# A change to a kernel

A Trainium2 kernel in raw Bass. Each change is traced through the code before it is run; then its result is given, and at the end why.

## The inputs

From the reference program:

~~~python
D_MODEL = 1024
BATCH = 1
SEQ = 256
DEPTH = 2
N_A_LAYERS = DEPTH // 2
N_B_LAYERS = DEPTH - N_A_LAYERS
A_HEADS = 8
A_DK = 128
A_DV = 128
A_KEY_W = A_HEADS * A_DK
A_VAL_W = A_HEADS * A_DV
A_CONV_CH = 2 * A_KEY_W + A_VAL_W
A_IN_W = A_CONV_CH + A_VAL_W + 2 * A_HEADS
CONV_W = 4
CHUNK = 64
B_HEADS = 8
B_DH = 128
B_W = B_HEADS * B_DH
MOBA_BLOCK = 256
MOBA_TOPK = 3
Q_SUB = 32
N_BUCKETS = 32
MAX_DIST = 2048
EPS = 1e-6
N_MIXERS = 2
RET_HEADS = 4
RET_QK_DIM = D_MODEL // RET_HEADS
RET_V_DIM = 2 * D_MODEL // RET_HEADS
RET_QK_WIDTH = RET_HEADS * RET_QK_DIM
RET_WIDTH = RET_HEADS * RET_V_DIM
ROPE_BASE = 10000.0
ATT_HEADS = 16
ATT_HEAD_DIM = 2 * D_MODEL // ATT_HEADS
ATT_WIDTH = ATT_HEADS * ATT_HEAD_DIM
LEFT_CHUNKS = 8
BAND = (LEFT_CHUNKS + 1) * CHUNK
MAX_REL = 2 * CHUNK
N_RET_LAYERS = (DEPTH + 1) // 2
N_ATT_LAYERS = DEPTH // 2
_drawn_inputs = setup_inputs
def setup_inputs(seed=0):
    out = dict(first_inputs(seed))
    for name, value in second_inputs(seed + 1).items():
        if name != "x":
            out[name + "_2"] = value
    return out
def setup_inputs(seed=0):
    import zlib
    import numpy as np
    out = dict(_drawn_inputs(seed))
    spreads = {}
    factors = {'a_norm_g': 4.999,
     'a_out_norm_g': 8.0,
     'kv_norm_g': 8.0,
     'b_norm_g': 8.0,
     'rel_bias': 2.736,
     'final_norm_g': 4.723,
     'att_q_g_2': 7.877,
     'att_k_g_2': 7.725}
    for name, (base, spread) in spreads.items():
        noise = np.random.default_rng([zlib.crc32(name.encode()), seed]).standard_normal(out[name].shape)
        drawn = base * np.exp(spread * noise) if base else spread * noise
        out[name] = jnp.asarray(drawn.astype(out[name].dtype))
    for name, factor in factors.items():
        out[name] = (out[name] * factor).astype(out[name].dtype)
    return out
~~~

## The kernel

This version passes the check below. Parts that the changes do not touch are left out, as marked.

~~~python
import numpy as np
import concourse.bass as bass
from concourse import mybir
from contextlib import ExitStack
P = 128
S = 256
D = 1024
KT = D // P
HEADS = 8
DH = 128
EPS = 1e-6
F32 = mybir.dt.float32
F32R = mybir.dt.float32r
I32 = mybir.dt.int32
U8 = mybir.dt.uint8
ALU = mybir.AluOpType
ACT = mybir.ActivationFunctionType
AX = mybir.AxisListType
NEG = -1e30
COLS = {}
_at = 0
for _name, _n in (("a_norm", 8), ("kv_norm", 8), ("b_norm", 8), ("final_norm", 8), ("norm2", 16), ("ret_gn", 16),
# ... lines 23 to 26 left out
N_COLS = _at
C_IDENT, C_CAUSAL, C_STRICT, C_ONEHOT, N_CONST = 0, 128, 256, 384, 640
LEVELS = 7
N_CHUNKS = 112
RAW = 3
UNITS = 4
ADA_UNITS = 48
JOB_OUT_A, JOB_B, JOB_OUT_B, JOB_C, JOB_OUT_C, JOB_D, JOB_OUT_D, N_JOBS = 16, 20, 36, 40, 64, 68, 100, 104
def chunks_of(job):
    if job < JOB_OUT_C:
        return [job]
    if job < JOB_D:
        return [JOB_OUT_C + 2 * (job - JOB_OUT_C) + h for h in range(2)]
    if job < JOB_OUT_D:
        return [job + 4]
    return [JOB_OUT_D + 4 + 2 * (job - JOB_OUT_D) + h for h in range(2)]
def two_blocks(nc, x_in, wts, ada_w, cols_in, const_in, lmask_in, w_ab, rel_b, rel_d, dtab, pos, out,
               scr_b, scr_d):
    ctx = ExitStack()
    with ctx:
        def sb(name, shape, dt=F32):
            return ctx.enter_context(nc.sbuf_tensor(name, shape, dt))
        def sem(name):
            return ctx.enter_context(nc.semaphore(name))
# ... lines 51 to 53 left out
        hhi = sb("hhi", [P, KT, S], F32R)
        hlo = sb("hlo", [P, KT, S], F32R)
# ... lines 56 to 71 left out
        def col(name, k=0):
            return cols[:, COLS[name] + k:COLS[name] + k + 1]
        def A(at, *shape, parts=P):
            n = int(np.prod(shape))
            v = ar[0:parts, at:at + n]
            if len(shape) == 2:
                v = v.rearrange("p (a b) -> p a b", a=shape[0])
            if len(shape) == 3:
                v = v.rearrange("p (a b c) -> p a b c", a=shape[0], b=shape[1])
            return v
# ... lines 82 to 104 left out
        bias_at = 0
# ... lines 106 to 126 left out
        ps = [ctx.enter_context(nc.psum_tensor(f"ps{i}", [P, 512], F32)) for i in range(8)]
        pj = [ps[0], ps[1]]
        ssb = ps[2]
        def v2(b, w=S):
            return b[:, :].rearrange("p (a b) -> p a b", b=w)
        def group_banks(g):
            return (ps[0], ps[1], ps[7], ps[2]) if g % 2 else (ps[3], ps[4], ps[5], ps[6])
# ... lines 134 to 194 left out
        ada_step_sem = sem("ada_step")
        mod_ok_sem = sem("mod_ok")
        sc_ok_sem = sem("sc_ok")
        m_ok_sem = sem("m_ok")
# ... lines 199 to 223 left out
        def _(sp):
            sp.dma_start(x[:, 0:4, :], x_in[:, 0:4, :]).then_inc(x_in_sem, 16)
            sp.dma_start(x[:, 4:8, :], x_in[:, 4:8, :]).then_inc(x_in_sem, 16)
            sp.dma_start(cols[:, :], cols_in).then_inc(cols_in_sem, 16)
            for c in range(N_CHUNKS):
                if c >= RAW:
                    sp.wait_ge(lo_ok_sem, max(2 * (c - RAW) + 2, 0))
                sp.dma_start(raw[:, c % RAW, :, :].rearrange("p a b -> p (a b)"), wts[c]).then_inc(raw_in[c % RAW], 16)
                if c == 0:
                    sp.dma_start(cst[:, :], const_in).then_inc(const_in_sem, 16)
                    sp.dma_start(A(6144, 8, 16), w_ab).then_inc(ab_in_sem, 16)
                    sp.dma_start(mask_in, lmask_in).then_inc(lmask_in_sem, 16)
                    sp.dma_start(A(8192, 8, parts=32), rel_b).then_inc(rel_in_sem, 16)
                for u in range(ADA_UNITS):
                    if c == (JOB_B + 1 + 3 * u // 4 if u < 24 else JOB_C + 1 + (u - 24)):
                        if u < 2:
                            sp.wait_ge(o_split_sem, 4)
                        else:
                            sp.wait_ge(ada_mul_sem, u - 1)
                        sp.dma_start(ring[:, u % 2, :, :].rearrange("p a b -> p (a b)"), ada_w[u]).then_inc(ada_in[u % 2], 16)
                if c == JOB_C:
                    sp.wait_ge(t_soft_sem, 8)
                    sp.dma_start(posi[:, :], pos.partition_broadcast(P)).then_inc(pos_in_sem, 16)
                    sp.dma_start(dmat[:, :, :], dtab).then_inc(dtab_in_sem, 16)
            for b in range(2):
                sp.wait_ge(bank_free[b], N_JOBS // 2)
            sp.dma_start(out, x[:, :, :]).then_inc(out_ok_sem, 16)
            sp.wait_ge(out_ok_sem, 16)
        @block.gpsimd
        def _(pool):
            pool.memset(ones[:, :], 1.0).then_inc(ones_ok_sem, 1)
            pool.memset(epsc[:, 0:1], EPS).then_inc(ones_ok_sem, 1)
            pool.memset(epsc[:, 1:2], 1.0).then_inc(ones_ok_sem, 1)
            pool.memset(pre[:, :, 0:3], 0.0).then_inc(ones_ok_sem, 1)
            pool.memset(fb[0:8, 256:512], NEG).then_inc(ones_ok_sem, 1)
            pool.memset(rt16[:, 3, :], 1.0).then_inc(ones_ok_sem, 1)
            pool.wait_ge(lmask_in_sem, 16)
            for lv in range(LEVELS):
                pool.tensor_copy(lmask[:, lv, :].rearrange("p (a b) -> p a b", a=4),
                                 mask_in[:, 64 * lv:64 * lv + 64].unsqueeze(1).to_broadcast([P, 4, 64])).then_inc(mask_ok_sem, 1)
            pool.wait_ge(const_in_sem, 16)
            pool.wait_ge(conv_ok_sem, 24)
            pool.tensor_copy(tt[:, :, :], ident.unsqueeze(1).to_broadcast([P, 16, P])).then_inc(tt_ok_sem, 1)
            def ada_unit(u):
                b = ring[:, u % 2, :, :]
                pool.wait_ge(ada_in[u % 2], 16 * (u // 2 + 1))
                pool.tensor_tensor(b, b, sil[:, :].unsqueeze(2).to_broadcast([P, KT, P]), ALU.mult).then_inc(ada_step_sem, 1)
                pool.wait_ge(ada_step_sem, 3 * u + 1)
                pool.tensor_tensor(b[:, 0:4, :], b[:, 0:4, :], b[:, 4:8, :], ALU.add).then_inc(ada_step_sem, 1)
                pool.wait_ge(ada_step_sem, 3 * u + 2)
                pool.tensor_tensor(b[:, 0:2, :], b[:, 0:2, :], b[:, 2:4, :], ALU.add).then_inc(ada_step_sem, 1)
                pool.wait_ge(ada_step_sem, 3 * u + 3)
                if u >= 6:
                    pool.wait_ge(ada_used_sem, u - 5)
                pool.tensor_tensor(ada_sum[:, u % 6, :], b[:, 0, :], b[:, 1, :], ALU.add).then_inc(ada_mul_sem, 1)
            pool.wait_ge(bias_sb_sem, 1)
            pool.dma_start(scr_b.rearrange("p h t -> h p t"), fb[0:8, :].unsqueeze(1).to_broadcast([8, P, 512])).then_inc(scr_out_sem, 16)
            pool.wait_ge(scr_out_sem, 16)
            pool.wait_ge(o_split_sem, 4)
            bias_b = A(bias_at, 8, 384)
            pool.dma_start(bias_b[:, :, 0:256], bass.AP(scr_b.tensor, 127, [[8 * 512 - 1, P], [512, 8], [1, 256]])).then_inc(bias_ok_sem, 16)
            pool.dma_start(bias_b[:, :, 256:384], bass.AP(scr_b.tensor, 255, [[8 * 512 - 1, P], [512, 8], [1, 128]])).then_inc(bias_ok_sem, 16)
            pool.wait_ge(sil_ok_sem, 1)
            for u in range(24):
                ada_unit(u)
            pool.wait_ge(bias_sb_sem, 1)
            pool.dma_start(fb[:, 127:384], rel_d).then_inc(rel_d_in_sem, 16)
            pool.wait_ge(rel_d_in_sem, 16)
            pool.tensor_scalar(fb[:, 0:127], fb[:, 127:254], 0.0, fb[:, 127:128], ALU.mult, ALU.add).then_inc(boot_sem, 1)
            pool.tensor_scalar(fb[:, 384:512], fb[:, 255:383], 0.0, fb[:, 383:384], ALU.mult, ALU.add).then_inc(boot_sem, 1)
            pool.wait_ge(boot_sem, 2)
            pool.dma_start(scr_d.rearrange("p h t -> h p t"), fb[:, :].unsqueeze(1).to_broadcast([16, P, 512])).then_inc(scr_out_sem, 16)
            pool.wait_ge(scr_out_sem, 32)
            for u in range(24, ADA_UNITS):
                ada_unit(u)
            pool.wait_ge(o_split_sem, 12)
            bias_d = A(bias_at, 16, 384)
            for h0 in range(0, 16, 8):
                pool.dma_start(bias_d[:, h0:h0 + 8, 0:256], bass.AP(scr_d.tensor, 127 + 512 * h0, [[16 * 512 - 1, P], [512, 8], [1, 256]])).then_inc(bias_ok_sem, 16)
                pool.dma_start(bias_d[:, h0:h0 + 8, 256:384], bass.AP(scr_d.tensor, 255 + 512 * h0, [[16 * 512 - 1, P], [512, 8], [1, 128]])).then_inc(bias_ok_sem, 16)
            pool.wait_ge(bias_ok_sem, 32 + 64)
            pool.memset(bias_d[0:64, :, 192:256], NEG).then_inc(boot_sem, 1)
            pool.memset(bias_d[0:64, :, 320:384], NEG).then_inc(boot_sem, 1)
        @block.tensor
        def _(pe):
            own_ss = [0]
            def mm(o, l, r, start, stop, skip=True):
                return pe.matmul(o, l, r, start=start, stop=stop, skip_group_check=skip)
            def job(J, form, hi, lo, ready=None):
                bank = v2(pj[J % 2])
                pe.wait_ge(bank_free[J % 2], J // 2)
                cs = chunks_of(J)
                for n, c in enumerate(cs):
                    for half in range(2):
                        unit = 2 * c + half
                        pe.wait_ge(lo_ok_sem, unit + 1)
                        for kk in range(4):
                            k = 4 * half + kk
                            kx = 8 * n + k
                            if ready is not None and k % 2 == 0 and n == 0:
                                pe.wait_ge(h_ok_sem, ready + k // 2 + 1)
                            for t in range(2):
                                w = slice(t * P, t * P + P)
                                for a, (ws, hs) in enumerate(((whi, hi), (whi, lo), (wlo, hi))):
                                    first = n == 0 and k == 0 and t == 0 and a == 0
                                    last = n == len(cs) - 1 and k == KT - 1 and a == 2
                                    if form == "T":
                                        m = mm(bank[:, t, :], ws[:, unit % UNITS, kk, w], hs[:, kx, :], first, last)
                                    else:
                                        m = mm(bank[:, t, :], hs[:, kx, w], ws[:, unit % UNITS, kk, :], first, last)
                        m.then_inc(w_units_sem, 1)
            def sums(src, n, width, cnt_sem, cnt):
                pe.wait_ge(ss_read_sem, own_ss[0])
                for t in range(n):
                    if cnt_sem is not None:
                        pe.wait_ge(cnt_sem, cnt(t))
                    m = mm(ssb[:, 0:width], ones[:, :], src(t), t == 0, t == n - 1)
                m.then_inc(ss_ok_sem, 1)
                own_ss[0] += 1
            def ada(n):
                pe.wait_ge(mod_ok_sem, n)
                for u in range(6 * n, 6 * n + 6):
                    pe.wait_ge(ada_mul_sem, u + 1)
                    mm(ps[7][:, u % 6:u % 6 + 1], ada_sum[:, u % 6, :], ones[:, 0:1], True, True).then_inc(ada_used_sem, 1)
            pe.wait_ge(ones_ok_sem, 6)
            sums(lambda t: xsq_a[:, t, :], 8, S, sq_ok_sem, lambda t: t // 2 + 1)
            pe.wait_ge(const_in_sem, 16)
            def turn_values(i):
                pe.wait_ge(vsil_ok_sem, i + 1)
                pe.wait_ge(vb_ok_sem, i)
                for n in range(4):
                    m = pe.transpose(ps[3][:, n * P:n * P + P], vsil[:, n // 2, (n % 2) * P:(n % 2) * P + P], ident)
                m.then_inc(vT_ok_sem, 1)
            def key_sums(i):
                sums(lambda t: sq_a[:, 2:4, :], 1, 512, qk_sq_sem, lambda t: 2 * i + 2)
            for i in range(4):
                job(3 * i, "T", hhi, hlo, ready=0 if i == 0 else None)
                if i:
                    key_sums(i - 1)
# ... lines 363 to 368 left out
                if i:
                    turn_values(i - 1)
                job(3 * i + 1, "T", hhi, hlo)
                if i == 0:
                    pe.wait_ge(ab_in_sem, 16)
# ... lines 374 to 376 left out
                    pe.wait_ge(rel_in_sem, 16)
                    mm(ps[4][0:8, 0:S], A(8192, 8, parts=32), onehot, True, True).then_inc(bias_ps_sem, 1)
                job(3 * i + 2, "T", hhi, hlo)
                sums(lambda t: sq_a[:, 0:2, :], 1, 512, qk_sq_sem, lambda t: 2 * i + 1)
            job(12, "T", hhi, hlo)
            key_sums(3)
            turn_values(3)
            z_step = [0]
            def z_part():
# ... lines 386 to 393 left out
                for t in range(2):
                    for a, (ws, hs) in enumerate(((whi, hhi), (whi, hlo), (wlo, hhi))):
                        m = mm(v2(pj[J % 2])[:, t, :], ws[:, unit % UNITS, kk, t * P:t * P + P], hs[:, k, :],
                               k == 0 and t == 0 and a == 0, k == KT - 1 and a == 2)
# ... lines 398 to 400 left out
            def keys_turned(c, b0, b1):
                for h in range(8):
                    m = pe.transpose((b0 if h < 4 else b1)[:, (h % 4) * P:(h % 4) * P + P], kh[:, h, c * P:c * P + P], ident)
                m.then_inc(kT_ok_sem, 1)
# ... lines 405 to 431 left out
            for lv in range(LEVELS):
                n = 1 << lv
                for g in range(4):
# ... lines 435 to 437 left out
                    for m4 in range(4):
                        blk = 4 * g + m4
                        T = tt[:, blk, :].rearrange("p (a two b) -> p a two b", two=2, b=n)[:, :, 0, :]
# ... lines 441 to 462 left out
            for g in range(2):
                for n in range(4):
                    h = 4 * g + n
                    m = mm(ps[2 + g][:, n * P:n * P + P], uu[:, h, :], vb[:, h, :], True, True)
                m.then_inc(un_ok_sem, 1)
            for g in range(2):
                for n in range(4):
                    h = 4 * g + n
                    m = mm(ps[4 + g][:, n * P:n * P + P], kbe[:, h, :], uu[:, 8 + h, :], True, True)
                m.then_inc(wt_ok_sem, 1)
            for g in range(2):
                pe.wait_ge(vn_ok_sem, g + 1)
                for n in range(4):
                    h = 4 * g + n
                    m = mm(ps[6 + g][:, n * P:n * P + P], kdec[:, h, :], vn0[:, h, :], True, True)
                m.then_inc(st_ok_sem, 1)
            for g in range(2):
                pe.wait_ge(stv_sem, g + 1)
                pe.wait_ge(wv_sem, g + 1)
                for n in range(4):
                    h = 4 * g + n
                    mm(ps[2 + g][:, n * P:n * P + P], uu[:, 8 + h, :], vb[:, 8 + h, :], n == 0, False)
                    m = mm(ps[2 + g][:, n * P:n * P + P], wt_[:, h, :], st1[:, h, :], False, n == 3)
                m.then_inc(vn1_ok_sem, 1)
            pe.wait_ge(egb_sem, 2)
            for i in range(4):
# ... lines 489 to 491 left out
                for n in range(2):
                    h = 2 * i + n
                    mm(b[:, n * S:n * S + P], vn0[:, h, :], qkd[:, h, :], n == 0, False)
                    mm(b[:, n * S + P:n * S + S], st1[:, h, :], qh[:, h, P:S], False, False)
                    m = mm(b[:, n * S + P:n * S + S], vn1[:, h, :], qkd[:, 8 + h, :], False, n == 1)
                m.then_inc(o_ok_sem, 1)
                sums(lambda t: osq[:, 2 * (i % 2):2 * (i % 2) + 2, :], 1, 512, o_sq_sem, lambda t: i + 1)
            pe.wait_ge(o_split_sem, 4)
            for J in range(JOB_OUT_A, JOB_B):
                job(J, "T", ohi, olo)
            def x_sums(n):
                sums(lambda t: xsq[:, t, :], 8, S, sq_ok_sem, lambda t: 4 * n + t // 2 + 1)
            def attend(J0, pairs, soft0, o0, h_q, h_kv, normed, ready, extra):
                def turn(i):
                    pe.wait_ge(p_soft_sem, soft0 + i + 1)
                    for hh in range(2):
                        pe.wait_ge(pT_v_sem, 2 * (soft0 + i) + hh)
                        for a, c0 in enumerate((256, 0, 128)):
                            m = pe.transpose(ps[5][:, a * P:a * P + P], ts[:, hh, c0:c0 + P], ident)
                        m.then_inc(pT_ok_sem, 1)
                def mix(i):
                    pe.wait_ge(pT_v_sem, 2 * (soft0 + i) + 2)
                    Jv = J0 + 4 * i + 3
                    pe.wait_ge(bank_free[Jv % 2], Jv // 2 + 1)
                    pe.wait_ge(o_split_sem, o0 + i)
                    for hh in range(2):
                        mm(ps[6][:, hh * S:hh * S + S], vs[:, 0, hh * P:hh * P + P], pt[:, hh, 0:256], hh == 0, False)
                        m = mm(ps[6][:, hh * S + P:hh * S + S], vs[:, 1, hh * P:hh * P + P], pt[:, hh, 256:384], False, hh == 1)
                    m.then_inc(o_ok_sem, 1)
                for i in range(pairs):
                    J = J0 + 4 * i
                    job(J, "T", *h_q, ready=ready[0] if i == 0 else None)
                    job(J + 1, "T", *h_kv, ready=ready[1] if i == 0 else None)
                    if i:
                        turn(i - 1)
                    extra(i, 0)
                    if normed:
                        sums(lambda t: sqb[:, 0:2, :], 1, 512, qk_sq_sem, lambda t: 8 + 2 * i + 1)
                    job(J + 2, "T", *h_q)
                    if i:
                        mix(i - 1)
                    extra(i, 1)
                    if normed:
                        sums(lambda t: sqb[:, 2:4, :], 1, 512, qk_sq_sem, lambda t: 8 + 2 * i + 2)
                    job(J + 3, "S", *h_kv)
                    if normed:
                        pe.wait_ge(qk_ok_sem, 8 + 2 * i + 2)
                    else:
                        for b in range(2):
                            pe.wait_ge(bank_free[b], J // 2 + 1)
                    pe.wait_ge(t_soft_sem, 2 * (soft0 + i))
                    for hh in range(2):
                        mm(ps[3 + hh][:, 0:256], qn[:, hh, P:S], kn[:, hh, :], True, False)
                        m = mm(ps[3 + hh][:, 256:384], qn[:, hh, 0:P], kn[:, hh, 0:P], False, True)
                        m.then_inc(s_ok_sem, 1)
                turn(pairs - 1)
                mix(pairs - 1)
            x_sums(1)
            def ada_b(i, part):
                if part and i:
                    ada(i - 1)
            attend(JOB_B, 4, 0, 4, (ohi[:, 8:16, :], olo[:, 8:16, :]), (hhi, hlo), False, (4, 8), ada_b)
            pe.wait_ge(o_split_sem, 8)
            for J in range(JOB_OUT_B, JOB_C):
                job(J, "T", ohi, olo)
            x_sums(2)
            ada(3)
            x_sums(3)
            def mix_c(h):
                for Jv in (JOB_C + 6 * h + 4, JOB_C + 6 * h + 5):
                    pe.wait_ge(bank_free[Jv % 2], Jv // 2 + 1)
                pe.wait_ge(sd_ok_sem, h + 1)
                pe.wait_ge(o_split_sem, 8 + h)
                for t in range(4):
                    b = ps[3 + t // 2]
                    c0 = (t % 2) * S
                    mm(b[:, c0:c0 + S], vs[:, 0, t * P:t * P + P], sd[:, 0:256], t % 2 == 0, False)
                    m = mm(b[:, c0 + P:c0 + S], vs[:, 1, t * P:t * P + P], sd[:, 256:384], False, t % 2 == 1)
                m.then_inc(o_ok_sem, 1)
            def sums_c(h):
                sums(lambda t: sq4[:, t, :], 4, S, o_sq_sem, lambda t: 4 + h + 1)
            for h in range(4):
                J = JOB_C + 6 * h
                job(J, "T", hhi, hlo, ready=12 if h == 0 else None)
                if h:
                    mix_c(h - 1)
                job(J + 1, "T", hhi, hlo)
                job(J + 2, "T", hhi, hlo)
                if h:
                    sums_c(h - 1)
                    ada(3 + h)
                pe.wait_ge(rope_ok_sem, 2 * h + 2)
                pe.wait_ge(sd_ok_sem, h)
                for kt in range(2):
                    mm(ps[5][:, 0:256], kn[:, kt, 0:P], qn[:, kt, :], kt == 0, False)
                    m = mm(ps[5][:, 256:384], kn[:, kt, P:S], qn[:, kt, P:S], False, kt == 1)
                m.then_inc(sc_ok_sem, 1)
                job(J + 3, "T", hhi, hlo)
                job(J + 4, "S", hhi, hlo)
                job(J + 5, "S", hhi, hlo)
            mix_c(3)
            sums_c(3)
            ada(7)
            pe.wait_ge(o_split_sem, 12)
            for J in range(JOB_OUT_C, JOB_D):
                job(J, "T", ohi, olo)
            x_sums(4)
            attend(JOB_D, 8, 4, 12, (hhi, hlo), (hhi, hlo), True, (16, 16), lambda i, p: None)
            pe.wait_ge(o_split_sem, 20)
            for J in range(JOB_OUT_D, N_JOBS):
                job(J, "T", ohi, olo)
        @block.scalar
        def _(act):
            ss_n = [0]
            def ln_exp_set():
                act.add_instruction(mybir.InstLoadActFuncSet(name=nc.get_next_instruction_name(), act_func_set_id=6, ins=[], outs=[]))
            def high(c):
                if c >= N_CHUNKS:
                    return
                for half in range(2):
                    unit = 2 * c + half
                    act.wait_ge(raw_in[c % RAW], 16 * (c // RAW + 1))
                    act.wait_ge(w_units_sem, max(unit + 1 - UNITS, 0))
                    act.wait_ge(lo_ok_sem, max(unit + 1 - UNITS, 0))
                    act.activation(whi[:, unit % UNITS, :, :], raw[:, c % RAW, 4 * half:4 * half + 4, :], ACT.Copy).then_inc(hi_ok_sem, 1)
            def at_job(J):
                for c in chunks_of(J):
                    high(c + 1)
                act.wait_ge(w_units_sem, 2 * chunks_of(J)[-1] + 2)
            def bank(J):
                return v2(pj[J % 2])
            def bank_taken(e, J):
                e.wait_ge(bank_free[J % 2], J // 2 + 1)
            def rsqrt(dst, width, scale):
                ss_n[0] += 1
                act.wait_ge(ss_ok_sem, ss_n[0])
                act.activation(dst, ssb[:, 0:width] if len(dst.shape) == 2 else v2(ssb), ACT.Ln, scale=scale, bias=epsc[:, 0:1]).then_inc(ss_read_sem, 1)
                act.wait_ge(ss_read_sem, ss_n[0])
                act.activation(dst, dst, ACT.Exp, scale=-0.5).then_inc(rs_ok_sem, 1)
            def split_h(prep, src, dst):
                for t in range(4):
                    act.wait_ge(hf_ok_sem, 8 * prep + 2 * t + 2)
                    act.activation(dst[:, 2 * t:2 * t + 2, :], src[:, 2 * t:2 * t + 2, :], ACT.Copy).then_inc(hh_ok_sem, 1)
            def square_x(J0):
                for n in range(4):
                    J = J0 + n
                    for c in chunks_of(J):
                        high(c + 1)
                    bank_taken(act, J)
                    act.activation(xsq[:, 2 * n:2 * n + 2, :], x[:, 2 * n:2 * n + 2, :], ACT.Square).then_inc(sq_ok_sem, 1)
# ... lines 642 to 647 left out
            high(0)
            split_h(0, hf_a, hhi)
            act.wait_ge(cols_in_sem, 16)
            act.activation(sil[:, :], cols[:, COLS["cond"]:COLS["cond"] + KT], ACT.Silu).then_inc(sil_ok_sem, 1)
            for i in range(4):
                for k in range(3):
                    J = 3 * i + k
                    at_job(J)
                    act.wait_ge(conv_ok_sem, max(6 * (i - 1) + 2 * k + 2, 0))
                    act.activation(pre[:, 2 * k:2 * k + 2, 3:259], bank(J), ACT.Copy).then_inc(bank_free[J % 2], 1)
                    if k == 0 and i:
                        rsqrt(rs_a[:, 2:4, :], 512, 1.0)
                    if k:
# ... lines 661 to 695 left out
            def gate_z(J):
                i = J - 12
                act.wait_ge(w_units_sem, 2 * J + 2)
                act.activation(zt[:, 2 * i:2 * i + 2, :], bank(J), ACT.Silu).then_inc(bank_free[J % 2], 1)
# ... lines 700 to 727 left out
            def attend(J0, pairs, soft0, v0, normed):
                def soft(i):
                    si = soft0 + i
                    for hh in range(2):
                        act.wait_ge(m_ok_sem, 2 * si + hh + 1)
                        for a, (c0, c1) in enumerate(((0, 256), (256, 384))):
                            k = 2 * hh + a
                            m = act.activation(ts[:, hh, c0:c1], ts[:, hh, c0:c1], ACT.Exp, bias=sm[:, 0, k:k + 1], accum_out=sm[:, 1, k:k + 1])
                        m.then_inc(e_soft_sem, 1)
                def turned(i):
                    for hh in range(2):
                        act.wait_ge(pT_ok_sem, 2 * (soft0 + i) + hh + 1)
                        act.activation(pt[:, hh, :], ps[5][:, 0:384], ACT.Copy).then_inc(pT_v_sem, 1)
                def split_c(J):
                    for c in chunks_of(J):
                        high(c + 1)
                for i in range(pairs):
                    J = J0 + 4 * i
                    split_c(J)
                    if i:
                        if normed:
                            ln_exp_set()
                        soft(i - 1)
                    for k, (raw_, to) in enumerate(((qraw, qn), (kraw, kn))):
                        if k:
                            split_c(J + 1)
                        act.wait_ge(w_units_sem, 2 * chunks_of(J + k)[-1] + 2)
                        if normed:
                            act.activation(sqb[:, 2 * k:2 * k + 2, :], bank(J + k), ACT.Square).then_inc(qk_sq_sem, 1)
                            act.wait_ge(qk_ok_sem, max(8 + 2 * (i - 1) + k + 1, 0))
                            act.activation(raw_[:, :, :], bank(J + k), ACT.Copy).then_inc(bank_free[(J + k) % 2], 1)
                        else:
                            act.wait_ge(s_ok_sem, 2 * (soft0 + i))
                            act.activation(to[:, :, :], bank(J + k), ACT.Copy).then_inc(bank_free[(J + k) % 2], 1)
                    if i:
                        turned(i - 1)
                    if normed:
                        if i == 0:
                            ln_exp_set()
                        rsqrt(rsb[:, 0:2, :], 512, 1.0 / DH)
                    split_c(J + 2)
                    split_c(J + 3)
                    if normed:
                        rsqrt(rsb[:, 2:4, :], 512, 1.0 / DH)
                    act.wait_ge(w_units_sem, 2 * chunks_of(J + 2)[-1] + 2)
                    act.activation(zs[:, 2 * (i % 2):2 * (i % 2) + 2, :], bank(J + 2), ACT.Silu).then_inc(bank_free[J % 2], 1)
                    act.wait_ge(w_units_sem, 2 * chunks_of(J + 3)[-1] + 2)
                    act.wait_ge(o_ok_sem, v0 + i)
                    act.activation(vs[:, :, 0:256], bank(J + 3), ACT.Copy).then_inc(bank_free[(J + 3) % 2], 1)
                ln_exp_set()
                soft(pairs - 1)
                turned(pairs - 1)
# ... lines 780 to 795 left out
            for h in range(5):
                J = JOB_C + 6 * h
# ... lines 798 to 829 left out
        def _(dve):
            steps = [0]
            def own(ins):
                steps[0] += 1
                ins.then_inc(dve_own_sem, 1)
            rs_n = [0]
            def low(c):
                if c >= N_CHUNKS:
                    return
                for half in range(2):
                    unit = 2 * c + half
                    dve.wait_ge(hi_ok_sem, unit + 1)
                    dve.tensor_tensor(wlo[:, unit % UNITS, :, :], raw[:, c % RAW, 4 * half:4 * half + 4, :],
                                      whi[:, unit % UNITS, :, :].bitcast(F32), ALU.subtract).then_inc(lo_ok_sem, 1)
            def lows(J):
                for c in chunks_of(J):
                    low(c + 1)
            def sums_done(J):
                dve.wait_ge(w_units_sem, 2 * chunks_of(J)[-1] + 2)
            def bank(J):
                return v2(pj[J % 2])
            def next_rs():
                rs_n[0] += 1
                dve.wait_ge(rs_ok_sem, rs_n[0])
            def wide(v, n):
                return v.unsqueeze(1).to_broadcast([P, n, v.shape[-1]])
            def prepare(prep, gain, shift, f, rs, hi, lo):
                def lo_part(p):
                    dve.wait_ge(hh_ok_sem, 4 * prep + p + 1)
                    r = slice(2 * p, 2 * p + 2)
                    dve.tensor_tensor(lo[:, r, :], f[:, r, :], hi[:, r, :].bitcast(F32), ALU.subtract).then_inc(h_ok_sem, 1)
                dve.wait_ge(h_ok_sem, 4 * prep)
                for t in range(KT):
                    m = dve.scalar_tensor_tensor(out=f[:, t, :], in0=x[:, t, :], scalar=gain(t), in1=rs, op0=ALU.mult, op1=ALU.mult)
                    if shift is not None:
                        own(m)
                        dve.wait_ge(dve_own_sem, steps[0])
                        m = dve.tensor_scalar(f[:, t, :], f[:, t, :], shift(t), None, ALU.add)
                    m.then_inc(hf_ok_sem, 1)
                    if t >= 3 and t % 2:
                        lo_part(t // 2 - 1)
                lo_part(3)
            def split_o(src, tile, n):
                dve.wait_ge(dve_own_sem, steps[0])
                r = slice(tile, tile + n)
                own(dve.tensor_copy(ohi[:, r, :], src))
                dve.wait_ge(dve_own_sem, steps[0])
                return dve.tensor_tensor(olo[:, r, :], src, ohi[:, r, :].bitcast(F32), ALU.subtract)
# ... lines 878 to 881 left out
            def conv(i, k, dst):
                dve.wait_ge(qk_ok_sem, max(2 * i - 1 if k == 0 else 2 * i, 0))
                for t in range(2):
                    tile = 8 * k + 2 * i + t
                    u = pre[:, 2 * k + t, :]
                    own(dve.tensor_scalar(dst[:, t, :], u[:, 3:259], col("conv", 4 * tile + 3), None, ALU.mult))
                    for j in (2, 1, 0):
                        dve.wait_ge(dve_own_sem, steps[0])
                        m = dve.scalar_tensor_tensor(out=dst[:, t, :], in0=u[:, j:j + S], scalar=col("conv", 4 * tile + j), in1=dst[:, t, :], op0=ALU.mult, op1=ALU.add)
                        if j:
                            own(m)
                    m.then_inc(conv_ok_sem, 1)
            def take_mod(i):
                dve.wait_ge(ada_used_sem, 6 * i + 6)
                a0 = COLS["ada_b"] + 6 * i
                dve.tensor_tensor(mod[:, 6 * i:6 * i + 6], ps[7][:, 0:6], cols[:, a0:a0 + 6], ALU.add).then_inc(mod_ok_sem, 1)
            def take_values(i):
                dve.wait_ge(vT_ok_sem, i + 1)
                for n in range(4):
                    h, c = 2 * i + n // 2, n % 2
                    m = dve.tensor_scalar(vb[:, 8 * c + h, :], ps[3][:, n * P:n * P + P], hc[:, 1, 8 * c + h:8 * c + h + 1], None, ALU.mult)
                m.then_inc(vb_ok_sem, 1)
            def l2_normalised(i, n):
                to, sc = ((qh, DH ** -0.5), (kh, 1.0))[n]
                next_rs()
                dve.scalar_tensor_tensor(out=to[:, 2 * i:2 * i + 2, :], in0=raw_a[:, 2 * n:2 * n + 2, :], scalar=sc, in1=rs_a[:, 2 * n:2 * n + 2, :], op0=ALU.mult, op1=ALU.mult).then_inc(qk_ok_sem, 1)
            dve.wait_ge(ones_ok_sem, 6)
            for i in range(4):
                for k in range(3):
                    J = 3 * i + k
# ... lines 912 to 949 left out
            def keys_by_position(c, to, w, b0, b1):
                dve.wait_ge(kT_ok_sem, 2 - c)
                for h in range(8):
                    m = dve.tensor_scalar(to[:, h, :], (b0 if h < 4 else b1)[:, (h % 4) * P:(h % 4) * P + P], w[:, h:h + 1], None, ALU.mult)
                m.then_inc(kcol_ok_sem, 1)
# ... lines 955 to 987 left out
            for lv in range(LEVELS):
# ... lines 989 to 991 left out
                for g in range(4):
                    dve.wait_ge(tp_ok_sem, 4 * lv + g + 1)
                    T = tt[:, 4 * g:4 * g + 4, :].rearrange("p g c -> p (g c)").rearrange("p (a two b) -> p a two b", two=2, b=n)[:, :, 0, :]
# ... lines 995 to 1006 left out
            def add_x(J0, gate=None):
                for n in range(4):
                    J = J0 + n
                    lows(J)
                    sums_done(J)
                    if gate is None:
                        dve.tensor_tensor(x[:, 2 * n:2 * n + 2, :], bank(J), x[:, 2 * n:2 * n + 2, :], ALU.add).then_inc(bank_free[J % 2], 1)
                    else:
                        for t in range(2):
                            k = 2 * n + t
                            m = dve.scalar_tensor_tensor(out=x[:, k, :], in0=bank(J)[:, t, :], scalar=mod[:, gate + k:gate + k + 1], in1=x[:, k, :], op0=ALU.mult, op1=ALU.add)
                        m.then_inc(bank_free[J % 2], 1)
            def attend(J0, pairs, soft0, bias, normed, modded):
                def scores_in(i):
                    si = soft0 + i
                    for hh in range(2):
                        dve.wait_ge(s_ok_sem, 2 * si + hh + 1)
                        dve.wait_ge(pT_ok_sem, max(2 * si + hh - 1, 0))
                        own_ts = dve.scalar_tensor_tensor(out=ts[:, hh, :], in0=ps[3 + hh][:, 0:384], scalar=DH ** -0.5, in1=bias[:, 2 * i + hh, :], op0=ALU.mult, op1=ALU.add)
                        own_ts.then_inc(t_soft_sem, 1)
                        dve.wait_ge(t_soft_sem, 2 * si + hh + 1)
                        for a, (c0, c1) in enumerate(((0, 256), (256, 384))):
                            m = dve.tensor_reduce(sm[:, 0, 2 * hh + a:2 * hh + a + 1], ts[:, hh, c0:c1], AX.X, ALU.max, negate=True)
                        m.then_inc(m_ok_sem, 1)
                def scale_p(i):
                    for hh in range(2):
                        dve.wait_ge(e_soft_sem, 2 * (soft0 + i) + hh + 1)
                        dve.wait_ge(p_soft_sem, soft0 + i)
                        own(dve.reciprocal(sm[:, 2, 2 * hh:2 * hh + 2], sm[:, 1, 2 * hh:2 * hh + 2]))
                        dve.wait_ge(dve_own_sem, steps[0])
                        for a, (c0, c1) in enumerate(((0, 256), (256, 384))):
                            m = dve.tensor_scalar(ts[:, hh, c0:c1], ts[:, hh, c0:c1], sm[:, 2, 2 * hh + a:2 * hh + a + 1], None, ALU.mult)
                    m.then_inc(p_soft_sem, 1)
                def finish(i):
                    dve.wait_ge(o_ok_sem, soft_o + i + 1)
                    dve.wait_ge(o_split_sem, soft_o + i)
                    dve.wait_ge(bank_free[J0 % 2], (J0 + 4 * i + 2) // 2 + 1)
                    own(dve.tensor_tensor(of[:, :, :], v2(ps[6]), zs[:, 2 * (i % 2):2 * (i % 2) + 2, :], ALU.mult))
                    split_o(of[:, :, :], 2 * i, 2).then_inc(o_split_sem, 1)
                soft_o = 4 if not normed else 12
                for i in range(pairs):
                    J = J0 + 4 * i
                    lows(J)
                    if i:
                        scores_in(i - 1)
                        scale_p(i - 1)
                    lows(J + 1)
                    lows(J + 2)
                    if normed:
                        next_rs()
                        dve.wait_ge(s_ok_sem, 2 * (soft0 + i))
                        dve.scalar_tensor_tensor(out=qn[:, :, :], in0=qraw[:, :, :], scalar=col("att_q"), in1=rsb[:, 0:2, :], op0=ALU.mult, op1=ALU.mult).then_inc(qk_ok_sem, 1)
                    lows(J + 3)
                    if normed:
                        next_rs()
                        dve.scalar_tensor_tensor(out=kn[:, :, :], in0=kraw[:, :, :], scalar=col("att_k"), in1=rsb[:, 2:4, :], op0=ALU.mult, op1=ALU.mult).then_inc(qk_ok_sem, 1)
                    if i:
                        finish(i - 1)
                    if modded and i:
                        take_mod(i - 1)
                scores_in(pairs - 1)
                scale_p(pairs - 1)
                finish(pairs - 1)
            add_x(JOB_OUT_A)
            next_rs()
            prepare(1, lambda t: col("b_norm", t), None, hf, rsb[:, 0, :], ohi[:, 8:16, :], olo[:, 8:16, :])
            prepare(2, lambda t: col("kv_norm", t), None, hf, rsb[:, 0, :], hhi, hlo)
            dve.wait_ge(bias_ok_sem, 32)
            attend(JOB_B, 4, 0, A(bias_at, 8, 384), False, True)
            add_x(JOB_OUT_B)
            next_rs()
            for t in range(KT):
                m = dve.scalar_tensor_tensor(out=x[:, t, :], in0=x[:, t, :], scalar=col("final_norm", t), in1=rsb[:, 0, :], op0=ALU.mult, op1=ALU.mult)
                if t % 2:
                    m.then_inc(xn_ok_sem, 1)
            take_mod(3)
            dve.wait_ge(mod_ok_sem, 4)
            def scaled_gain(l):
                own(dve.scalar_tensor_tensor(out=gsc[:, 8 * l:8 * l + 8], in0=mod[:, 24 * l + 8:24 * l + 16], scalar=1.0, in1=cols[:, COLS["norm2"] + 8 * l:COLS["norm2"] + 8 * l + 8], op0=ALU.add, op1=ALU.mult))
            scaled_gain(0)
            dve.wait_ge(dve_own_sem, steps[0])
            dve.wait_ge(pos_in_sem, 16)
            own(dve.tensor_copy(ang, posi))
            dve.wait_ge(dve_own_sem, steps[0])
            own(dve.tensor_scalar(ang, ang, col("inv_freq"), None, ALU.mult))
            dve.wait_ge(dve_own_sem, steps[0])
            own(dve.tensor_scalar(tr1, ang, float(1.0 / (2 * np.pi)), 12582912.0, ALU.mult, ALU.add))
            dve.wait_ge(dve_own_sem, steps[0])
            own(dve.tensor_scalar(tr1, tr1, 12582912.0, None, ALU.subtract))
            two_pi = 2 * np.pi
            c1 = 6.28125
# ... lines 1098 to 1104 left out
            own(dve.tensor_scalar(tr1, ang, lim, -lim, ALU.min, ALU.max))
            own(dve.tensor_scalar(ang, ang, float(np.pi / 2), None, ALU.add))
            dve.wait_ge(dve_own_sem, steps[0])
            own(dve.tensor_scalar(tr2, ang, float(np.pi), -two_pi, ALU.is_gt, ALU.mult))
# ... lines 1109 to 1112 left out
            next_rs()
            prepare(3, lambda t: gsc[:, t:t + 1], lambda t: mod[:, t:t + 1], hf, rsb[:, 0, :], hhi, hlo)
            dve.wait_ge(fin_rope_sem, 2)
            dve.wait_ge(dtab_in_sem, 16)
            def finish_c(h):
                next_rs()
                dve.wait_ge(o_split_sem, 8 + h)
                for b in range(2):
                    if b:
                        dve.wait_ge(dve_own_sem, steps[0])
                    own(dve.tensor_tensor(of[:, :, :], v2(ps[3 + b]), wide(rsb[:, 0, :], 2), ALU.mult))
                    dve.wait_ge(dve_own_sem, steps[0])
                    for t in range(2):
                        k = 2 * b + t
                        own(dve.scalar_tensor_tensor(out=of[:, t, :], in0=of[:, t, :], scalar=col("ret_gn", 4 * h + k), in1=zs_c[:, 4 * (h % 2) + k, :], op0=ALU.mult, op1=ALU.mult))
                    m = split_o(of[:, :, :], 4 * h + 2 * b, 2)
                    if b == 0:
                        own(m)
                m.then_inc(o_split_sem, 1)
            for h in range(4):
                J = JOB_C + 6 * h
# ... lines 1134 to 1143 left out
                    dve.tensor_tensor(to[:, 1, :], rt2[:, 0, :], rt1[:, 1, :], ALU.add).then_inc(rope_ok_sem, 1)
                lows(J + 2)
                lows(J + 3)
                dve.wait_ge(sc_ok_sem, h + 1)
                dve.wait_ge(o_ok_sem, 8 + h)
                dve.tensor_tensor(sd, ps[5][:, 0:384], dmat[:, h, :], ALU.mult).then_inc(sd_ok_sem, 1)
                lows(J + 4)
                if h:
                    finish_c(h - 1)
                    take_mod(3 + h)
                lows(J + 5)
            finish_c(3)
            take_mod(7)
            dve.wait_ge(mod_ok_sem, 8)
            add_x(JOB_OUT_C, gate=16)
            scaled_gain(1)
            dve.wait_ge(dve_own_sem, steps[0])
            next_rs()
            prepare(4, lambda t: gsc[:, 8 + t:9 + t], lambda t: mod[:, 24 + t:25 + t], hf, rsb[:, 0, :], hhi, hlo)
            dve.wait_ge(bias_ok_sem, 96)
            dve.wait_ge(boot_sem, 4)
            attend(JOB_D, 8, 4, A(bias_at, 16, 384), True, False)
            add_x(JOB_OUT_D, gate=40)
def shape_tables():
    import math
    cst = np.zeros((P, N_CONST), np.float32)
    cst[:, C_IDENT:C_IDENT + P] = np.eye(P)
    j, i = np.arange(P)[:, None], np.arange(P)[None, :]
    cst[:, C_CAUSAL:C_CAUSAL + P] = np.where(i >= j, 0, NEG)
    cst[:, C_STRICT:C_STRICT + P] = np.where(i > j, -1, 0)
    n = np.arange(S)
    nf = np.maximum(n, 1).astype(np.float32)
    large = 16 + (np.log(nf / np.float32(16)) / np.float32(math.log(2048 / 16)) * np.float32(16)).astype(np.int32)
    bucket = np.where(n < 16, n, np.minimum(large, 31))
    for t in range(S):
        cst[bucket[S - 1 - t], C_ONEHOT + t] = 1
    lmask = np.zeros((P, LEVELS, 64), np.int32)
    for lv in range(LEVELS):
        w = 1 << lv
        left = [c for c in range(P) if (c // w) % 2 == 0]
        for k, c in enumerate(left):
            lmask[c // (2 * w) * 2 * w + w:c // (2 * w) * 2 * w + 2 * w, lv, k] = 1
    dtab = np.zeros((P, 4, 384), np.float32)
    lg = np.log(1.0 - 2.0 ** (-5.0 - np.arange(4, dtype=np.float64)))
    jj, ii = np.arange(S)[:, None], np.arange(S)[None, :]
    for h in range(4):
        full = np.where(jj // 64 <= ii // 64, np.exp(lg[h] * np.abs(ii - jj)), 0) / 16
        dtab[:, h, 0:256] = full[0:P]
        dtab[:, h, 256:384] = full[P:, P:]
    inv = (1.0 / (np.float32(10000.0) ** (np.arange(0, 256, 2, dtype=np.float32) / np.float32(256)))).astype(np.float32)
    return cst, lmask.reshape(P, LEVELS * 64), dtab, inv
def laid_out(z):
    def split(w, rows0, cols0):
        return w[rows0:rows0 + D, cols0:cols0 + 256].reshape(KT, P, 256).transpose(1, 0, 2).reshape(P, KT * 256)
# ... lines 1198 to 1224 left out
    for n in range(4):
        for hf in range(2):
            chunks.append(split(z["att_w_out_2"][0], D * hf, 256 * n))
    ada = []
    for l in range(2):
        for u in range(24):
            ada.append(z["ada_w_2"][l][:, 128 * u:128 * u + 128].reshape(KT, P, 128).transpose(1, 0, 2).reshape(P, KT * 128))
    def down(v):
        return v.reshape(-1, P).T
# ... lines 1234 to 1238 left out
    cols = np.concatenate([down(z["a_norm_g"][0]), down(z["kv_norm_g"]), down(z["b_norm_g"][0]), down(z["final_norm_g"]),
                           down(z["norm_g_2"].reshape(-1)), down(z["ret_gn_g_2"][0]), down(z["att_q_g_2"][0]),
                           down(z["att_k_g_2"][0]), down(z["a_out_norm_g"][0]), conv, down(z["c_2"][0]),
                           down(z["ada_b_2"].reshape(-1)), rows, inv[:, None]], axis=1)
    return {
        "x_t": z["x"][0].T.reshape(KT, P, S).transpose(1, 0, 2),
        "weights": np.stack(chunks),
        "ada": np.stack(ada),
        "cols": cols,
        "consts": cst,
# ... lines 1249 to 1255 left out
def kernel(**inputs):
# ... lines 1257 to 1261 left out
    aps = [nc.dram_tensor(k, v.shape, mybir.dt.from_np(v.dtype), kind="ExternalInput").ap() for k, v in arrays.items()]
    out = nc.dram_tensor("out_t", (P, KT, S), F32, kind="ExternalOutput").ap()
    scr_b = nc.dram_tensor("bias_rows_b", (P, 8, 512), F32, kind="Internal").ap()
    scr_d = nc.dram_tensor("bias_rows_d", (P, 16, 512), F32, kind="Internal").ap()
# ... lines 1266 to 1271 left out
~~~

## The check

Each version is built for the chip and then run in the instruction-level simulator with its race detector on. The run must end, and the outputs must be finite and agree with the reference within bounds. A version can fail by a data race, a semaphore race, a deadlock, NaN or inf, wrong values, a read of memory that it has not written, or a refusal by the build. The simulator fills memory that was never written with NaN and refuses most reads of bytes that still belong to an earlier tile.

## Change 1, to the kernel above

~~~diff
--- before.py
+++ after.py
@@ -235,7 +235,7 @@
                     sp.dma_start(mask_in, lmask_in).then_inc(lmask_in_sem, 16)
                     sp.dma_start(A(8192, 8, parts=32), rel_b).then_inc(rel_in_sem, 16)
                 for u in range(ADA_UNITS):
-                    if c == (JOB_B + 1 + 3 * u // 4 if u < 24 else JOB_C + 1 + (u - 24)):
+                    if c == (JOB_B + 1 + u if u < 18 else JOB_C + (u - 18) if u < 42 else 76 + 2 * (u - 42)):
                         if u < 2:
                             sp.wait_ge(o_split_sem, 4)
                         else:
@@ -284,7 +284,7 @@
             pool.dma_start(bias_b[:, :, 0:256], bass.AP(scr_b.tensor, 127, [[8 * 512 - 1, P], [512, 8], [1, 256]])).then_inc(bias_ok_sem, 16)
             pool.dma_start(bias_b[:, :, 256:384], bass.AP(scr_b.tensor, 255, [[8 * 512 - 1, P], [512, 8], [1, 128]])).then_inc(bias_ok_sem, 16)
             pool.wait_ge(sil_ok_sem, 1)
-            for u in range(24):
+            for u in range(18):
                 ada_unit(u)
             pool.wait_ge(bias_sb_sem, 1)
             pool.dma_start(fb[:, 127:384], rel_d).then_inc(rel_d_in_sem, 16)
@@ -294,7 +294,7 @@
             pool.wait_ge(boot_sem, 2)
             pool.dma_start(scr_d.rearrange("p h t -> h p t"), fb[:, :].unsqueeze(1).to_broadcast([16, P, 512])).then_inc(scr_out_sem, 16)
             pool.wait_ge(scr_out_sem, 32)
-            for u in range(24, ADA_UNITS):
+            for u in range(18, 42):
                 ada_unit(u)
             pool.wait_ge(o_split_sem, 12)
             bias_d = A(bias_at, 16, 384)
@@ -304,6 +304,8 @@
             pool.wait_ge(bias_ok_sem, 32 + 64)
             pool.memset(bias_d[0:64, :, 192:256], NEG).then_inc(boot_sem, 1)
             pool.memset(bias_d[0:64, :, 320:384], NEG).then_inc(boot_sem, 1)
+            for u in range(42, ADA_UNITS):
+                ada_unit(u)
         @block.tensor
         def _(pe):
             own_ss = [0]
@@ -548,14 +550,14 @@
                 mix(pairs - 1)
             x_sums(1)
             def ada_b(i, part):
-                if part and i:
-                    ada(i - 1)
+                if part and i > 1:
+                    ada(i - 2)
             attend(JOB_B, 4, 0, 4, (ohi[:, 8:16, :], olo[:, 8:16, :]), (hhi, hlo), False, (4, 8), ada_b)
             pe.wait_ge(o_split_sem, 8)
             for J in range(JOB_OUT_B, JOB_C):
                 job(J, "T", ohi, olo)
             x_sums(2)
-            ada(3)
+            ada(2)
             x_sums(3)
             def mix_c(h):
                 for Jv in (JOB_C + 6 * h + 4, JOB_C + 6 * h + 5):
@@ -579,7 +581,7 @@
                 job(J + 2, "T", hhi, hlo)
                 if h:
                     sums_c(h - 1)
-                    ada(3 + h)
+                    ada(2 + h)
                 pe.wait_ge(rope_ok_sem, 2 * h + 2)
                 pe.wait_ge(sd_ok_sem, h)
                 for kt in range(2):
@@ -591,12 +593,15 @@
                 job(J + 5, "S", hhi, hlo)
             mix_c(3)
             sums_c(3)
-            ada(7)
+            ada(6)
             pe.wait_ge(o_split_sem, 12)
             for J in range(JOB_OUT_C, JOB_D):
                 job(J, "T", ohi, olo)
             x_sums(4)
-            attend(JOB_D, 8, 4, 12, (hhi, hlo), (hhi, hlo), True, (16, 16), lambda i, p: None)
+            def ada_d(i, part):
+                if part and i == 6:
+                    ada(7)
+            attend(JOB_D, 8, 4, 12, (hhi, hlo), (hhi, hlo), True, (16, 16), ada_d)
             pe.wait_ge(o_split_sem, 20)
             for J in range(JOB_OUT_D, N_JOBS):
                 job(J, "T", ohi, olo)
@@ -1062,8 +1067,8 @@
                         dve.scalar_tensor_tensor(out=kn[:, :, :], in0=kraw[:, :, :], scalar=col("att_k"), in1=rsb[:, 2:4, :], op0=ALU.mult, op1=ALU.mult).then_inc(qk_ok_sem, 1)
                     if i:
                         finish(i - 1)
-                    if modded and i:
-                        take_mod(i - 1)
+                    if i in modded:
+                        take_mod(modded[i])
                 scores_in(pairs - 1)
                 scale_p(pairs - 1)
                 finish(pairs - 1)
@@ -1072,15 +1077,15 @@
             prepare(1, lambda t: col("b_norm", t), None, hf, rsb[:, 0, :], ohi[:, 8:16, :], olo[:, 8:16, :])
             prepare(2, lambda t: col("kv_norm", t), None, hf, rsb[:, 0, :], hhi, hlo)
             dve.wait_ge(bias_ok_sem, 32)
-            attend(JOB_B, 4, 0, A(bias_at, 8, 384), False, True)
+            attend(JOB_B, 4, 0, A(bias_at, 8, 384), False, {2: 0, 3: 1})
             add_x(JOB_OUT_B)
             next_rs()
             for t in range(KT):
                 m = dve.scalar_tensor_tensor(out=x[:, t, :], in0=x[:, t, :], scalar=col("final_norm", t), in1=rsb[:, 0, :], op0=ALU.mult, op1=ALU.mult)
                 if t % 2:
                     m.then_inc(xn_ok_sem, 1)
-            take_mod(3)
-            dve.wait_ge(mod_ok_sem, 4)
+            take_mod(2)
+            dve.wait_ge(mod_ok_sem, 3)
             def scaled_gain(l):
                 own(dve.scalar_tensor_tensor(out=gsc[:, 8 * l:8 * l + 8], in0=mod[:, 24 * l + 8:24 * l + 16], scalar=1.0, in1=cols[:, COLS["norm2"] + 8 * l:COLS["norm2"] + 8 * l + 8], op0=ALU.add, op1=ALU.mult))
             scaled_gain(0)
@@ -1150,11 +1155,11 @@
                 lows(J + 4)
                 if h:
                     finish_c(h - 1)
-                    take_mod(3 + h)
+                    take_mod(2 + h)
                 lows(J + 5)
             finish_c(3)
-            take_mod(7)
-            dve.wait_ge(mod_ok_sem, 8)
+            take_mod(6)
+            dve.wait_ge(mod_ok_sem, 7)
             add_x(JOB_OUT_C, gate=16)
             scaled_gain(1)
             dve.wait_ge(dve_own_sem, steps[0])
@@ -1162,7 +1167,8 @@
             prepare(4, lambda t: gsc[:, 8 + t:9 + t], lambda t: mod[:, 24 + t:25 + t], hf, rsb[:, 0, :], hhi, hlo)
             dve.wait_ge(bias_ok_sem, 96)
             dve.wait_ge(boot_sem, 4)
-            attend(JOB_D, 8, 4, A(bias_at, 16, 384), True, False)
+            attend(JOB_D, 8, 4, A(bias_at, 16, 384), True, {6: 7})
+            dve.wait_ge(mod_ok_sem, 8)
             add_x(JOB_OUT_D, gate=40)
 def shape_tables():
     import math
~~~

### Trace

1. The diff, hunk by hunk.
- SP: the chunk `c` after which `ada_w[u]` is loaded into `ring[:, u % 2]` moves; waits on `o_split_sem` and `ada_mul_sem` keep their values.
- Pool: first `ada_unit` batch is 0..17.
- Pool: second batch is 18..41.
- Pool: new third batch 42..47, after the `bias_d` memsets.
- PE: `ada_b` runs `ada(0)` at i=2, `ada(1)` at i=3.
- PE: `ada(2)` before `x_sums(3)`; `ada(2 + h)` in the C loop; `ada(6)` after `sums_c(3)`.
- PE: new `ada(7)` at pair 6 of the D attention, writing `ps[7][:, 0:6]`.
- DVE: `take_mod` follows a dictionary; B uses `{2: 0, 3: 1}`.
- DVE: `take_mod(2)` then `mod_ok_sem` 3, before `scaled_gain(0)`.
- DVE: `take_mod(2 + h)`; `take_mod(6)` then `mod_ok_sem` 7.
- DVE: D uses `{6: 7}`; new wait `mod_ok_sem` 8 before `add_x(JOB_OUT_D, gate=40)`.

2. Load schedule. u=0..17 load at c=21..38, u=18..41 at c=40..63, u=42..47 at c=76, 78, ..., 86. Each unit meets exactly one c below 112, in rising u. The pool order stays 0..47, so `ada_in`, `ada_step_sem` (3u+1..3u+3) and `ada_mul_sem` count as before.

3. Columns of `mod`. `take_mod(i)` writes `mod[:, 6 * i:6 * i + 6]`. Is any column read before its group?
- `scaled_gain(0)` reads 8..15 (groups 1, 2) and `prepare(3)` reads `mod[:, t:t + 1]`, 0..7 (groups 0, 1). Both follow `dve.wait_ge(mod_ok_sem, 3)`, which covers columns 0..17.
- `add_x(JOB_OUT_C, gate=16)` reads 16..23 (groups 2, 3); `scaled_gain(1)` reads 32..39 (groups 5, 6); `prepare(4)` reads 24..31 (groups 4, 5). The wait for 7 covers columns 0..41.
- `gate=40` reads 40..47 (groups 6, 7), behind the new wait for 8.
`mod_ok_sem` has `take_mod` as its one producer, called 0, 1, 2, 3, 4, 5, 6, 7 in DVE program order. Every read is covered.

4. Handshake on `ps[7]` and `ada_sum`. `ada(n)` waits `mod_ok_sem` n before overwriting columns 0..5, and `ada_mul_sem` u+1 before reading `ada_sum[:, u % 6]`. `take_mod(i)` waits `ada_used_sem` 6i+6, raised by the matmuls themselves. Pool waits `ada_used_sem` u-5 before reusing a slot: u=42 needs 37, given by `ada(6)`. PE calls 0, 1, 2, then 3, 4, 5 (h=1..3), 6, 7. The indices pair with the DVE list.

5. Deadlock in B? SP waits `ada_mul_sem` u-1 for unit u, that is pool unit u-2, which needs `ada_used_sem` u-7.
- u=8 at c=29 needs unit 6 and so the first matmul of `ada(0)`. That sits at i=2 after job 30, and SP has not yet issued chunk 30 until it passes c=29.
- The order inside the loop matters: the unit load comes after the DMA of chunk c, so the block at u=8 holds chunk 30 back. Pairs are J=20, 24, 28, 32; at i=2, `extra(i, 1)` follows `job(J + 2)`, job 30, whose `pe.wait_ge(lo_ok_sem, unit + 1)` needs chunk 30 split.
This is a suspicion that needs the counts checked exactly.

6. Exact counts. `c == JOB_B + 1 + u` with `JOB_B` = 20 gives u=8 at c=29. SP then runs `sp.wait_ge(ada_mul_sem, u - 1)`, value 7. `ada_mul_sem` rises by one per finished unit, so 7 means units 0..6 are finished. Unit 6 takes `if u >= 6: pool.wait_ge(ada_used_sem, u - 5)`, value 1, before the add that increments `ada_mul_sem`. `ada_used_sem` is incremented only by the matmuls in `ada`. The earlier unit u=7 at c=28 waits for 6, units 0..5, which need no matmul; it passes. So SP stops at c=29 until the first matmul of `ada(0)`.

7. When PE reaches `ada(0)`. `ada_b` fires for `part and i > 1`, first at `extra(2, 1)`. In `attend` the order is `job(J + 2, "T", *h_q)`, `mix(i - 1)`, `extra(i, 1)`. With J=28, job 30 comes first. `chunks_of(30)` is `[30]`, so unit 60 waits `lo_ok_sem` 61. That needs DVE's `low(30)`, which waits `hi_ok_sem` 61, which needs ACT's `high(30)`, which waits `raw_in[30 % 3]` for 16 × (30 // 3 + 1) = 176. The eleventh load into slot 0 is chunk 30. SP issues it only in trip c=30, after the wait of trip c=29. The cycle closes: SP waits on pool unit 6, pool on PE's `ada(0)`, PE on chunk 30, chunk 30 on SP. It holds on every schedule.

8. Cross-check against the passing code. There `ada(0)` sits at i=1, after job 26, and u=8 loads at c = 21 + 24 // 4 = 27. Chunks up to 27 are issued before that wait. Job 26 needs chunk 26, ACT's `split_c(26)` needs chunk 27; both are out, so the wait clears. Next, u=14 at c=31 needs `ada(1)` after job 30; chunk 31 is out by then. The counting method agrees with a kernel that runs. In the changed version the matmul moves four jobs later and the wait only two chunks later, so the margin is gone.

9. Anything earlier than the stall? Units 0 and 1 wait `o_split_sem` 4 as before, at c=21 and 22. Units 2..7 load behind `ada_mul_sem` u-1, which orders each `ring` overwrite after the last read of that slot by unit u-2. No new access occurs before c=29; DVE's `take_mod(0)` lies beyond the stall. All operands keep their engines and memories, so the build has nothing new to refuse in the printed lines.

10. Remaining places, briefly.
- u=14 at c=35 needs `ada(1)`, after job 34; chunk 35 is already issued, so this one would clear.
- u=20 at c=42 needs `ada(2)`, after job 39; clear.
- u=26 at c=48 needs `ada(3)`, after job 48; chunk 48 is out, but ACT's and DVE's look-ahead lines in the C loop are partly left out, so this is not settled.
- u=44 at c=80 needs unit 42, behind `o_split_sem` 12 and `ada(6)`; both precede job 64. `ada(7)` follows job 94, long after c=86.
None of these is reached.

11. Weighing. The column coverage and semaphore pairing are sound, the riskiest read, `gate=40`, being closed by the new wait for 8. The one certain fault is the cycle of steps 6 and 7: SP held at `ada_mul_sem` 7 in trip c=29, pool at `ada_used_sem` 1, PE inside job 30 at `lo_ok_sem` 61, ACT at `raw_in[0]` 176. No race or bad read is found ahead of it. The forecast is that the run stops in a deadlock during the B attention.

Verdict before the run: it deadlocks (chance of passing: 3 in 100).

### Result

The version deadlocked.

~~~text
DeadlockException: Deadlock detected!
simulate(): machine quiescent with 21 timeline(s) still parked — deadlock:
  core 0 I-10303: parked on SemWait { wait: SyncWait { sync_type: semaphore, id: 111, ant_name: Some("hi_ok"), wait_mode: sem_ge_imm, wait_value: Some(61), wait_reg: None }, receive_overhead_ns: 7 }
  core 0 I-133: parked on SemWait { wait: SyncWait { sync_type: semaphore, id: 160, ant_name: Some("ada_mul"), wait_mode: sem_ge_imm, wait_value: Some(7), wait_reg: None }, receive_overhead_ns: 0 }
  core 0 I-3183: parked on SemWait { wait: SyncWait { sync_type: semaphore, id: 175, ant_name: Some("pT_v"), wait_mode: sem_ge_imm, wait_value: Some(3), wait_reg: None }, receive_overhead_ns: 29 }
[cut]
~~~

## Trying a fix

Steps 6 and 7 found it: SP parks at `ada_mul` 7, DVE at `hi_ok` 61. PE parks sooner, in `turn(1)` at `pT_v` 3, because ACT's `high(30)` precedes `turned(1)`. Unit 8 must load after chunk 30; unit 26, equally one chunk early against the passing schedule, moves too.

~~~diff
--- before.py
+++ after.py
@@ -236,5 +236,5 @@
                     sp.dma_start(A(8192, 8, parts=32), rel_b).then_inc(rel_in_sem, 16)
                 for u in range(ADA_UNITS):
-                    if c == (JOB_B + 1 + u if u < 18 else JOB_C + (u - 18) if u < 42 else 76 + 2 * (u - 42)):
+                    if c == (JOB_B + 2 + u if u < 18 else JOB_C + 1 + (u - 18) if u < 42 else 76 + 2 * (u - 42)):
                         if u < 2:
                             sp.wait_ge(o_split_sem, 4)
~~~

Chunk 30 now leaves before unit 8 waits, so `turned(1)`, job 30 and `ada(0)` can finish; unit 14 at c=36 follows chunk 34. Units 18..41 use c=41..64, the margins that the passing kernel gave units 24..47 against the next `ada` call. Units 42..47 keep their places. The remaining risk is `ring` or `ada_sum` sharing bytes with something in the D attention, which the left-out allocations hide; it looks modest. Chance of passing: 86 in 100.

The patched version passed the check.

The run confirms that the one-line patch cures the fault; the patched version was not run on a chip. It gives up one chunk of lead for units 0..41 and keeps the regrouping. "equally one chunk early" is loose for unit 8: the passing kernel's margin would put it at c=31, two chunks after c=29, and c=30 suffices. The shift of units 18..41 was not run alone, and its need rests on left-out ACT and DVE lines.

## Why change 1 failed

The rule comes from the code: SP issues each `ada_w` load after chunk c, so its wait holds back chunk c+1, and nothing that releases that wait may need it. Before the change, `ada(0)` followed job 26 with unit 8 at c=27, so every chunk up to 27 was out. A chip would hang too: the Trainium skill, Debugging Trainium Hangs, names unsatisfiable semaphore waits as a cause.

The trace in hindsight. Steps 6 and 7 decided it.

Step 11 is false in "PE inside job 30 at `lo_ok_sem` 61". Step 7 passed over `turn(i - 1)`, which precedes `job(J + 2)`; the missing chunk 30 is the cause either way.

The step 10 doubt about u=26 at c=48 rested on left-out ACT and DVE lines. The failing run stopped before that point, and the patched version moves the unit to c=49, so neither result settles it.

To carry over. When a producer-consumer handshake with few slots is rescheduled and its load waits on the same queue as the main weight stream, find the last chunk issued before each wait and check that the instruction releasing it, and everything that must finish before that instruction on any engine, the one-chunk look-ahead of ACT and DVE included, needs no later chunk.
